# A change to a kernel

A Trainium2 kernel in raw Bass. Each change is traced through the code before it is run; then its result is given, and at the end why.

## The inputs

From the reference program:

~~~python
D_MODEL = 1024
BATCH = 1
SEQ = 256
DEPTH = 2
D_MIX = D_MODEL
D_FF = 2816
NSA_HEADS = 8
NSA_KV_GROUPS = 2
NSA_HEAD_DIM = 64
NSA_GROUP_SIZE = NSA_HEADS // NSA_KV_GROUPS
NSA_OUT = NSA_HEADS * NSA_HEAD_DIM
NSA_KV_DIM = NSA_KV_GROUPS * NSA_HEAD_DIM
CMP_BLOCK = 32
CMP_STRIDE = 16
SLC_BLOCK = 64
SLC_TOPK = 8
WINDOW = 512
Q_BLOCK = 128
POOL_WINDOWS = (2, 4, 8, 16)
POOL_GROUPS = 4
POOL_GROUP_DIM = 64
POOL_DIM = POOL_GROUPS * POOL_GROUP_DIM
GLA_HEADS = 4
GLA_KEY_DIM = 32
GLA_VAL_DIM = 64
GLA_GATE_RANK = 16
GLA_TAU = 16.0
GLA_CHUNK = 64
GLA_QK = GLA_HEADS * GLA_KEY_DIM
GLA_OUT = GLA_HEADS * GLA_VAL_DIM
IN_SPLITS = (NSA_OUT, NSA_KV_DIM, NSA_KV_DIM, NSA_KV_DIM, NSA_KV_DIM, NSA_KV_DIM, NSA_KV_DIM,
             3 * NSA_HEADS, POOL_DIM, GLA_QK, GLA_QK, GLA_OUT, GLA_GATE_RANK, GLA_OUT)
D_IN = NSA_OUT + 6 * NSA_KV_DIM + 3 * NSA_HEADS + POOL_DIM + 2 * GLA_QK + 2 * GLA_OUT + GLA_GATE_RANK
ALPHA = (2.0 * DEPTH) ** 0.25
LN_EPS = 1e-5
def setup_inputs(seed=0):
    out = dict(first_inputs(seed))
    for name, value in second_inputs(seed + 1).items():
        if name != "x":
            out[name + "_2"] = value
    return out
def setup_inputs(seed=0):
    import zlib
    import numpy as np
    out = dict(_drawn_inputs(seed))
    spreads = {}
    factors = {'cmp_pe': 3.684,
     'gla_ba': 3.363,
     'gla_norm_g': 3.501,
     'ada_b_2': 2.834,
     'ln_mix_b_2': 3.331,
     'ln_ffn_g_2': 8.388,
     'ln_ffn_b_2': 9.415,
     'mlstm_conv_b_2': 4.379,
     'mlstm_norm_w_2': 35.122,
     'mlstm_skip_2': 42.294,
     's5_lambda_re_2': 64.0,
     's5_lambda_im_2': 54.36,
     's5_b_re_2': 47.824,
     's5_b_im_2': 63.448,
     's5_c_re_2': 63.232,
     's5_c_im_2': 49.792,
     's5_log_dt_2': 40.752,
     's5_b_glu_2': 23.86,
     'ln_mix_g_2': 3.007}
    for name, (base, spread) in spreads.items():
        noise = np.random.default_rng([zlib.crc32(name.encode()), seed]).standard_normal(out[name].shape)
        drawn = base * np.exp(spread * noise) if base else spread * noise
        out[name] = __import__('jax').numpy.asarray(drawn.astype(out[name].dtype))
    for name, factor in factors.items():
        out[name] = (out[name] * factor).astype(out[name].dtype)
    return out
~~~

## The kernel

This version passes the check below. Parts that the changes do not touch are left out, as marked.

~~~python
from contextlib import ExitStack
import numpy as np
import concourse.bass as bass
from concourse import mybir
F32 = mybir.dt.float32
F32R = mybir.dt.float32r
U32 = mybir.dt.uint32
ALU = mybir.AluOpType
ACT = mybir.ActivationFunctionType
AX_X = mybir.AxisListType.X
P = 128
SEQ = 256
NT = SEQ // P
D = 1024
KD = D // P
DEPTH = 2
D_FF = 2816
CHUNK = 512
# ... lines 19 to 26 left out
HEADS, HD, GROUPS = 8, 64, 2
# ... lines 28 to 31 left out
GLA_H, GLA_K, GLA_V, GLA_CHUNK, GLA_TAU = 4, 32, 64, 64, 16.0
# ... lines 33 to 39 left out
ML_INNER, ML_HEADS, ML_CONV, QKV_BLOCK = 2 * D, 4, 4, 4
# ... lines 41 to 44 left out
EXPERTS = 8
# ... lines 46 to 48 left out
def shape_constants():
# ... lines 50 to 79 left out
    parts["experts"] = np.tile(np.arange(EXPERTS)[None, :], (P, 1))
    at, cols, start = {}, [], 0
    for name, a in parts.items():
        a = np.asarray(a, np.float32)
        at[name] = (start, a.shape[1])
        cols.append(a)
        start += a.shape[1]
    return at, np.ascontiguousarray(np.concatenate(cols, 1))
class Count:
    def __init__(self, sem):
        self.sem, self.value = sem, 0
# ... lines 91 to 97 left out
        self.sem, self.names = sem, list(names)
        self.at = {n: i + 1 for i, n in enumerate(self.names)}
# ... lines 100 to 105 left out
    def after(self, name, rep=0):
# ... lines 107 to 109 left out
        self.slot, self.landed, self.over, self.before = slot, landed, over, before
class Ring:
# ... lines 112 to 114 left out
    def take(self, slot=None, dmas=1, over=None):
        if slot is None:
            slot = self.next
            self.next = (slot + 1) % SLOTS
        self.landed[slot][0] += 16 * dmas
        if over is None:
            self.uses[slot] += 1
            over = self.freed[slot], self.uses[slot]
        before, self.over[slot] = self.over[slot], [over, over]
        return Panel(slot, self.landed[slot][0], over, [b for i, b in enumerate(before) if b is not None and b not in before[:i]])
    def take_place(self, place, over):
        slot, at = divmod(place, 2)
        self.landed[slot][at] += 16
        before, self.over[slot][at] = self.over[slot][at], over
# ... lines 129 to 131 left out
        self.place, self.landed, self.before = place, landed, before
# ... lines 133 to 145 left out
def build_program(nc, A, out, const_at, upto=None):
    stages = STAGES if upto is None else STAGES[:STAGES.index(upto) + 1]
    with ExitStack() as ctx:
        program(nc, A, out, const_at, stages, ctx)
def program(nc, A, out, const_at, stages, ctx):
    def sb(name, shape, dt=F32):
        return ctx.enter_context(nc.sbuf_tensor(name, shape, dt))
    def sem(name):
        return ctx.enter_context(nc.semaphore(name))
# ... lines 155 to 161 left out
    x = sb("x", [P, NT, D])
    lnp = sb("lnp", [P, 3, D])
# ... lines 164 to 182 left out
    router = sb("router", [P, KD, EXPERTS])
    mod_col = sb("mod_col", [P, DEPTH, 6, KD])
    gate_dram = nc.dram_tensor("gate_rows", [4, D], F32, kind="Internal").ap()
    ARENA = 18480
    places = (("ring", [P, SLOTS, SLOT]), ("tail", [P, HALF]), ("xT", [P, KD, SEQ]), ("z", [P, NT, D]), ("arena", [P, ARENA]))
    with ExitStack() as named:
        ring, tail, xT, z, arena = (named.enter_context(nc.sbuf_tensor(n, shape, F32)) for n, shape in places)
    ring_r, tail_r, xT_r, z_r, arena_r = (sb(n + "_r", shape, F32R) for n, shape in places)
    class Carve:
        def __init__(self, start=0, end=ARENA, of=None):
            self.at, self.end, self.of = start, end, arena if of is None else of
        def take(self, *dims, parts=P):
            n = int(np.prod(dims))
            v = self.of[0:parts, self.at:self.at + n]
            self.at += n
            assert self.at <= self.end, (self.at, self.end)
            if len(dims) == 1:
                return v
            names = "abcd"[:len(dims)]
            return v.rearrange(f"p ({' '.join(names)}) -> p {' '.join(names)}", **dict(zip(names[1:], dims[1:])))
    cv = Carve()
    cols_a_nat = cv.take(P)
    cols_b_nat = cv.take(P)
    lam_nat = cv.take(P, parts=96)
    dt_nat = cv.take(2, parts=96)
    pe_nat = cv.take(DEPTH * 2, 2, HD, parts=CMP_BLOCK)
    ring_landed = [sem(f"ring_landed{i}") for i in range(SLOTS + 1)]
    half_landed = [sem(f"half_landed{i}") for i in range(SLOTS - 1)]
    ring_freed = [sem(f"ring_freed{i}") for i in range(SLOTS + 1)]
    x_landed, consts_landed, params_landed = sem("x_landed"), sem("consts_landed"), sem("params_landed")
    params_clear = sem("params_clear")
    mix_params_landed, second_params_landed = sem("mix_params_landed"), sem("second_params_landed")
    param_rows = sem("param_rows")
    param_cols = sem("param_cols")
    param_ready = sem("param_ready")
    dve_step, act_step, pool_step = sem("dve_step"), sem("act_step"), sem("pool_step")
    lnp_landed = sem("lnp_landed")
    first_tile_done = sem("first_tile_done")
    acc_done = sem("acc_done")
    var_ready, std_ready = sem("var_ready"), sem("std_ready")
    x_ready = sem("x_ready")
    x_turned, xT_ready = sem("x_turned"), sem("xT_ready")
    upper_ready, lower_ready, halves_used = sem("upper_ready"), sem("lower_ready"), sem("halves_used")
    xh_ready, xl_ready = sem("xh_ready"), sem("xl_ready")
    act_ready, h_ready = sem("act_ready"), sem("h_ready")
    h_turned, hT_ready, hL_ready = sem("h_turned"), sem("hT_ready"), sem("hL_ready")
    ada_landed = [sem(f"ada_landed{j}") for j in range(2)]
    ada_ready, mod_done, mod_ready, gate_row_ready, gate_stored = (
        sem("ada_ready"), sem("mod_done"), sem("mod_ready"), sem("gate_row_ready"), sem("gate_stored"))
    b_landed, c_landed, bias_landed = sem("b_landed"), sem("c_landed"), sem("bias_landed")
    route_done, routed, route_exp = sem("route_done"), sem("routed"), sem("route_exp")
    chosen, ranked, over_ready = sem("chosen"), sem("ranked"), sem("over_ready")
    pick_ready, gathered, xg_ready = sem("pick_ready"), sem("gathered"), sem("xg_ready")
# ... lines 236 to 241 stand in the diff
    six = range(6)
    mixP = Events(sem("mix_pe"), ["ga", "gqk", "pre", "gv", "gr", "q0", "q1", "kdT", "at", "kskw", "dS", "vs", "vwgl", "kcvc",
                                  "gla0", "gla1", "s0", "s1", "cmp1", "t0", "t1", "v0", "s2", "v1", "s3", "cmp2", "sc",
                                  "t2", "u", "s4", "v2", "pool1", "t3", "pool2", "v3", "s5", "pcT", "oC", "t4", "oc0",
                                  "v4", "t5", "oc1", "wo0"])
    mixA = Events(sem("mix_act"), ["ga", "abs", "ex", "ln1", "eb", "enb", "ekd", "sr", "q0", "q1", "kdT", "kskw", "vs", "vw",
                                   "gates", "sq0", "sq1", "ss_std", "e0", "e1", "pT0", "pT1", "g1", "e2", "e3", "pT2",
                                   "pc_exp", "u", "pool1", "pT3", "e4", "pool2", "pcT", "oC", "oT0", "pT4", "e5", "pT5",
                                   "oT1"])
    mixV = Events(sem("mix_dve"), ["gqk", "gl_v", "gl_b", "gl_dd", "gv", "gl_kd", "at", "s_blk", "zc", "ss", "m0", "m1", "oC0",
                                   "oC1", "p0", "p1", "pT0", "pT1", "m2", "g1rep", "m3", "kcT", "vblk", "p2", "pc_bias",
                                   "pc_sub", "pT2", "p3", "pc", "m4", "pT3", "p4", "m5", "pT4", "p5", "pT5"])
    mixG = Events(sem("mix_pool"), ["zeros", "sr"])
    eight = range(8)
    turned = [f"{t}{i}" for t in range(NT) for i in range(4)]
    mlP = Events(sem("ml_pe"), [f"in{j}" for j in range(9)] + ["reps"] + [f"in{j}" for j in range(9, 16)] +
                 ["gates", "v0", "v1", "gsel"] + [f"v{j}" for j in range(2, 8)] + ["F"] + [f"q{j}" for j in six] +
                 ["abc", "q6", "q7", "S0", "S1", "T0", "T1"] + [f"n{j}" for j in eight] + [f"h{i}" for i in turned] +
                 ["wo0", "wo1", "wo2"])
    mlA = Events(sem("ml_act"), ["up0", "up1", "xh0", "xh1"] + [n for j in eight for n in (f"up{j + 2}", f"in{j}")] +
                 [n for j in range(8, 16) for n in (f"up{j + 2}", f"in{j}", f"xc{j - 8}") if n not in ("up16", "up17")] +
                 ["parts", "abs", "ex", "ln1"] + [f"q{j}" for j in eight] +
                 ["E0", "E1", "em", "T0", "T1", "skip0", "hstd0", "skip1", "skip2", "skip3", "hstd1"])
    mlV = Events(sem("ml_dve"), ["lo0", "xl0", "xl1", "lo1", "bd_v", "spread"] +
                 [n for j in eight for n in (f"lo{j + 2}", f"conv{j}")] +
                 ["lo10", "gate_fold", "lo11", "qk_fold"] + [f"lo{j}" for j in range(12, 16)] + ["bd_q", "v0", "v1", "v2", "gts"] +
                 [f"v{j}" for j in range(3, 8)] +
                 ["logf", "diag", "am0", "am1", "m0", "m1", "sd0", "sd1", "mv0", "hn0", "hs00", "hs01", "hs02", "hs03",
                  "mv1", "hn1", "hs10", "hs11", "hs12", "hs13"])
    mlG = Events(sem("ml_pool"), ["zeros"] + [f"y{i}" for i in turned])
    S5_UNITS = 2 * KD
    def s5_pe_order():
        names = []
        for n in range(S5_UNITS + 4):
            if n < S5_UNITS:
# ... lines 277 to 347 left out
    def landed_half(pn, e=None):
        slot, at = divmod(pn.place, 2)
        n = pn.landed if e is None else e * STRIDE["landed"][slot][at] + pn.landed
        return (ring_landed, half_landed)[at][slot], n
    def place(pn, of=None):
        slot, at = divmod(pn.place, 2)
        return (ring if of is None else of)[:, slot, at * HALF:(at + 1) * HALF]
# ... lines 355 to 361 left out
    def load_half(sp, pn, src, e=None):
        if pn.before is not None:
            freed, n = pn.before
            sp.wait_ge(freed, n if e is None else e * FFN_HALVES + n)
# ... lines 366 to 396 left out
    def mix_params_sp(sp):
# ... lines 398 to 405 left out
        for i in range(2):
            half = slice(i * HD, (i + 1) * HD)
# ... lines 408 to 471 left out
    def modulate(eng, q, i):
# ... lines 473 to 475 left out
        for k in range(4):
            dst, src = xT[:, 4 * b + k, t * P:(t + 1) * P], psum[:, i, k * P:(k + 1) * P]
            scale, shift = (mod_col[:, l, 3 * w + v, 4 * b + k:4 * b + k + 1] for v in (1, 0))
            if eng is nc.scalar:
# ... lines 480 to 489 left out
    def split_xT_dve(dve, q, t):
        for b in range(2):
            i = 2 * t + b
            part = slice(4 * b, 4 * b + 4), slice(t * P, (t + 1) * P)
            dve.wait_ge(xT_ready, 4 * q + i + 1)
            dve.tensor_tensor(xT_r[:, part[0], part[1]], psum[:, i, :].rearrange("p (k n) -> p k n", k=4),
                              xh[:, t, part[0], :], ALU.subtract).then_inc(xl_ready, 1)
# ... lines 497 to 499 left out
    def split_u_dve(dve, n, t):
        part = slice(t * P, (t + 1) * P)
        dve.wait_ge(xh_ready, NT * n + t + 1)
        dve.tensor_tensor(xT_r[:, :, part], xT[:, :, part], xh[:, t, :, :], ALU.subtract).then_inc(xl_ready, 2)
# ... lines 504 to 522 left out
    def ln_dve(dve, step, m, source, ready, between=None, measured=None, own=None):
        half = m in (0, 2, 3, 5)
# ... lines 525 to 527 left out
        def residual(t):
            if own is not None:
# ... lines 530 to 539 left out
        def statistics(t):
            if own is None:
# ... lines 542 to 545 left out
        def center(t):
            dve.scalar_tensor_tensor(z[:, t, :], z[:, t, :], mv[:, t, 0:1], lnp[:, 0, :], ALU.subtract,
# ... lines 548 to 556 left out
        statistics(0)
        dve.wait_ge(lnp_landed, lnp_count(m))
        dve.wait_ge(var_ready, NT * m + 1)
        center(0)
        scale(0)
        if between is not None:
            between()
        dve.wait_ge(*ready[1])
        residual(1)
        statistics(1)
        if measured is not None:
            measured()
        dve.wait_ge(var_ready, NT * m + 2)
        center(1)
        scale(1)
    def ln_act(act, m, t):
        half = m in (0, 2, 3, 5)
        if m == 0 and t == 0:
            act.wait_ge(param_rows, 1)
        act.wait_ge(var_ready, NT * m + t + 1)
        act.activation(std[:, t:t + 1], mv[:, t, 1:2], ACT.Sqrt,
                       bias=eps[:, 0:1] if half else eps[:, 1:2]).then_inc(std_ready, 1)
    def acc(t, half=None):
        if half is None:
            return psum[:, 4 + 2 * t:6 + 2 * t, :].rearrange("p b n -> p (b n)")
        return psum[:, 4 + 2 * t + half, :]
    FFN_OF = {0: 0, 2: 1, 3: 2, 5: 3, 7: 4}
    cv = Carve(of=arena_r)
    hT = cv.take(FT, SEQ)
    hTl = cv.take(FT, SEQ)
    cv = Carve(cv.at)
    act_g = cv.take(2, CHUNK)
    h = cv.take(2, CHUNK)
    ada_acc = cv.take(CHUNK)
    ada_w = cv.take(2, KD, CHUNK // 2)
    ada_w_end = cv.at
# ... lines 593 to 600 stand in the diff
    cv = Carve(of=arena_r)
    hT_slots, hTl_slots = cv.take(FT, P), cv.take(FT, P)
    xg = cv.take(KD, P)
# ... lines 604 to 613 stand in the diff
            self.n = key if isinstance(key, int) else None
            runs = key if e is None else e + 5
            self.halves = runs * FFN_HALVES
            self.first = key * NG if e is None else e * (NC * tiles) + 5 * NG
            self.hT, self.hTl = (hT, hTl) if tiles == NT else (hT_slots, hTl_slots)
        def next(self):
            return Pass(self.key, self.tiles, self.e + 1)
        def x_parts(self, k, t):
            if self.tiles == 1:
                return xg[:, k, :], xgl[:, k, :]
            return xh[:, t, k, :], xT_r[:, k, t * P:(t + 1) * P]
        def h_parts(self, f, t):
            return self.hT[:, f, t * P:(t + 1) * P], self.hTl[:, f, t * P:(t + 1) * P]
        def banks(self, c, t):
            b = 2 * self.tiles * ((c + 1) % 2) + 2 * t
            return psum[:, b, :], psum[:, b + 1, :]
        def groups(self, c):
            return self.first + self.tiles * (c + 1)
        def before(self, g, lag=2):
            v = self.first + (g - lag + 1)
            return v if not isinstance(v, int) or v > 0 else None
    def half_of(i):
        if i < UP_HALVES:
            c, j = divmod(i, 4)
            return ("g", c, j) if j < (2 if c < NC - 1 else 1) else ("u", c, j - (2 if c < NC - 1 else 1))
        return "d", 2 * (i - UP_HALVES), 0
    def ffn_sp(sp, key, wg, wu, wd, e=None):
        for i in range(FFN_HALVES):
            kind, c, j = half_of(i)
            if kind == "d":
                src = rows(wd)[:, c:c + 2, :]
            else:
                c0, w = CHUNKS[c]
                k = slice(j * KD // 2, (j + 1) * KD // 2) if c < NC - 1 else slice(0, KD)
                src = rows(wg if kind == "g" else wu)[:, k, c0:c0 + w]
            load_half(sp, PN[key, i], src, e)
# ... lines 650 to 655 left out
    def ffn_pe(pe, r):
# ... lines 657 to 726 left out
        def last_halves():
            q = [q for q in FFN_OF if FFN_OF[q] == r.n][0]
            last = range(FFN_HALVES - UPPERS, FFN_HALVES)
            for t in range(tiles):
                for i in last:
# ... lines 732 to 734 left out
                    up_ = upper[i % UPPERS].rearrange("p (f n) -> p f n", n=D)
                    low = place(PN[key, i], ring_r).rearrange("p (f n) -> p f n", n=D)
                    for f in range(2):
                        if t == 1 and (i, f) == (FFN_HALVES - 1, 1):
                            turn_x(pe, q + 1, 0)
                        for half in range(2):
                            cols = slice(half * CHUNK, (half + 1) * CHUNK)
                            mm = three(acc(t, half), r.h_parts(f0 + f, t), up_[:, f, cols], low[:, f, cols],
# ... lines 743 to 747 left out
        def half_down(i):
# ... lines 749 to 751 left out
            up_ = upper[i % UPPERS].rearrange("p (f n) -> p f n", n=D)
            low = low.rearrange("p (f n) -> p f n", n=D)
# ... lines 754 to 758 left out
            for f, t, half in products:
                cols = slice(half * CHUNK, (half + 1) * CHUNK)
                mm = three(acc(t, half), r.h_parts(f, t), up_[:, f - f0, cols],
                           low[:, f - f0, cols], f == 0, f == FT - 1)
# ... lines 763 to 786 left out
        has_mod = r.n is not None and r.n < 4
        for i in range(FFN_HALVES):
            if i < UP_HALVES and i % 4 == 0:
                c = i // 4
                if tiles == NT and e is not None and c == 0:
# ... lines 792 to 801 left out
            if r.n is not None and i < 3:
                if i == 0:
                    opening()
            elif r.n is not None and i >= FFN_HALVES - UPPERS:
# ... lines 806 to 827 left out
    def upper_act(act, r, i):
        act.wait_ge(*landed_half(PN[r.key, i], r.e))
        before = PN[r.key, "upper"][i // 2].before if r.e is None and i < UPPERS else []
        if before and before[0][0] is not halves_used:
            for b in before:
                act.wait_ge(*b)
        elif r.e is not None or r.key * FFN_HALVES + i >= UPPERS:
            act.wait_ge(halves_used, r.halves + (i - UPPERS + 1))
        act.copy(upper[i % UPPERS], place(PN[r.key, i])).then_inc(upper_ready, 1)
    def lower_dve(dve, r, i):
        raw, low = place(PN[r.key, i]), place(PN[r.key, i], ring_r)
        dve.wait_ge(upper_ready, r.halves + (i + 1))
        dve.tensor_tensor(low, raw, upper[i % UPPERS], ALU.subtract).then_inc(lower_ready, 1)
# ... lines 841 to 846 left out
    def ffn_act(act, r):
        tiles = r.tiles
        def silu(c):
            w = CHUNKS[c][1]
            for t in range(tiles):
                g = tiles * c + t
                v = r.before(g)
                if v is not None:
# ... lines 855 to 864 left out
        for i in range(FFN_HALVES):
            if i + 2 < FFN_HALVES:
                if i > 0 or r.n is None:
                    upper_act(act, r, i + 2)
            elif r.e is not None:
                with act.If(r.e < EXPERTS - 1):
# ... lines 871 to 883 left out
    def ffn_dve(dve, step, r):
        tiles = r.tiles
        def hidden(c):
# ... lines 887 to 889 left out
            for t in range(tiles):
                g = tiles * c + t
                v = r.before(g)
                if v is not None:
# ... lines 894 to 897 left out
        def lower_h(c):
            nf = CHUNKS[c][1] // P
            for t in range(tiles):
                part = slice(4 * c, 4 * c + nf), slice(t * P, (t + 1) * P)
                dve.wait_ge(hT_ready, r.first + (tiles * c + t + 1))
                dve.tensor_tensor(r.hTl[:, part[0], part[1]],
                                  r.banks(c, t)[0][:, 0:nf * P].rearrange("p (f n) -> p f n", f=nf),
                                  r.hT[:, part[0], part[1]], ALU.subtract).then_inc(hL_ready, 1)
        has_mod = r.n is not None and r.n < 4
        for i in range(FFN_HALVES):
            if i == UP_HALVES - 1 and r.e is None:
                lower_h(NC - 2)
            if i + 2 < FFN_HALVES:
                if i > 0 or r.n is None:
                    lower_dve(dve, r, i + 2)
            elif r.e is not None:
                with dve.If(r.e < EXPERTS - 1):
                    lower_dve(dve, r.next(), i + 2 - FFN_HALVES)
            if i - 1 in GATE_END and GATE_END[i - 1] > 0 or i == UP_HALVES + 1:
                c = GATE_END[i - 1] - 1 if i - 1 in GATE_END else NC - 1
                if i != UP_HALVES - 1 or r.e is not None:
# ... lines 919 to 959 left out
        v, part = divmod(a, 2)
# ... lines 961 to 992 left out
    cv = Carve()
# ... lines 994 to 1026 left out
    cv = Carve(cv.at, of=arena_r)
# ... lines 1028 to 1031 left out
    def bank(i):
        return psum[:, i, :]
    def mix_sp(sp, l):
# ... lines 1035 to 1048 left out
        for i in range(2):
            pn = PN["mix", l, "out", i]
            cols = slice(i * CHUNK, (i + 1) * CHUNK)
            attended = A["w_out"][l][0:NSA, cols].rearrange("(g r d) n -> g d r n", g=GROUPS, r=REP)
            dst = panel(pn, KD, CHUNK)
            load_panel(sp, pn, [(dst[g * HD:(g + 1) * HD, 0:REP, :], attended[g]) for g in range(GROUPS)] +
                       [(dst[:, REP:KD, :], rows(A["w_out"][l])[:, REP:KD, cols])])
# ... lines 1056 to 1058 left out
    def group_rows(g):
        return slice(g * HD, (g + 1) * HD)
# ... lines 1061 to 1063 left out
    def mix_pe(pe, l, q):
# ... lines 1065 to 1102 left out
        def values(i):
# ... lines 1104 to 1106 left out
            cols = slice(r0 * P, (r0 + nr) * P)
            for kt in range(t + 1):
                for g in range(GROUPS):
                    from_ = g * CHUNK + kt * nr * P
                    mm = pe.matmul(bank(1 + 2 * t)[group_rows(g), cols], vv[:, b, kt, g * HD:(g + 1) * HD],
# ... lines 1112 to 1149 left out
        for t in range(NT):
            for hh in range(GLA_H):
                part = slice(hh * GLA_K, (hh + 1) * GLA_K)
# ... lines 1153 to 1160 left out
        for n, dst in enumerate((half(5, 1), half(4, 0), half(5, 0))):
            part = slice((n % 2) * GLA_CHUNK, (n % 2 + 1) * GLA_CHUNK)
# ... lines 1163 to 1175 left out
        for t in range(NT):
            dst = half(1 + 2 * t, 0)
            for n in (2 * t, 2 * t + 1):
                part = slice((n % 2) * GLA_CHUNK, (n % 2 + 1) * GLA_CHUNK)
# ... lines 1180 to 1360 left out
    def mix_dve(dve, step, l):
        def link(ins):
            ins.then_inc(*step.one())
            dve.wait_ge(*step.now())
# ... lines 1365 to 1372 left out
        link(dve.scalar_tensor_tensor(gl_min, gl_min, 0.0, gl_abs, ALU.min, ALU.subtract))
# ... lines 1374 to 1376 left out
        dve.tensor_tensor(gl_ekd.rearrange("p (n c) -> p n c", c=GLA_CHUNK),
                          b4[:, :, GLA_CHUNK - 1:GLA_CHUNK].to_broadcast([P, 4, GLA_CHUNK]), b4, ALU.subtract)\
# ... lines 1379 to 1394 left out
        for n, (of, first) in enumerate(((5, SEQ), (4, 0), (5, 0))):
            for hh in range(GLA_H):
                part, cols = slice(hh * GLA_K, (hh + 1) * GLA_K), slice(hh * GLA_V, (hh + 1) * GLA_V)
                dS = bank(of)[part, first:first + SEQ][:, cols]
                if n == 0:
                    ins = dve.tensor_copy(s_blk[part, 1, cols], dS)
                else:
                    ins = dve.scalar_tensor_tensor(s_blk[part, n + 1, cols], s_blk[part, n, cols],
# ... lines 1403 to 1421 left out
        gate = gates[:, :, :].rearrange("p t (g r b) -> p t b g r", b=3, g=GROUPS)
# ... lines 1423 to 1427 left out
        def probs(i):
# ... lines 1429 to 1433 left out
            link(dve.tensor_tensor(w, w, gate[:, t, 1 + b, :, r0:r0 + nr], ALU.mult))
# ... lines 1435 to 1481 left out
        dve.tensor_tensor(pcf, pcf, pc_max.unsqueeze(2).to_broadcast([P, NT * HEADS, CMP_STRIDE]), ALU.subtract)\
# ... lines 1483 to 1493 left out
        link(dve.tensor_tensor(each, each, gate[:, :, 0, :, :], ALU.mult))
# ... lines 1495 to 1513 left out
    cv = Carve()
# ... lines 1515 to 1552 left out
    def mlstm_sp(sp):
# ... lines 1554 to 1557 left out
        for i in range(4):
            pn = PN["ml", "out", i]
            load_panel(sp, pn, [(panel(pn, 4, D), rows(A["mlstm_w_out_2"][0])[:, 4 * i:4 * i + 4, :])])
    ml_upper = [ring_r[:, 3, c0:c0 + HALF].rearrange("p (k n) -> p k n", k=KD) for c0 in (0, HALF)]
    ml_xh = tail_r[:, :].rearrange("p (k n) -> p k n", k=KD)
    def ml_half(j, of=None):
        w = (ring if of is None else of)[:, PN["ml", "in", j // 2].slot, :].rearrange("p (k n) -> p k n", k=KD)
# ... lines 1565 to 1574 left out
    def ml_lower_dve(dve, j):
        dve.wait_ge(*mlA.after(f"up{j}"))
        dve.tensor_tensor(ml_half(j, ring_r), ml_half(j), ml_upper[j % 2], ALU.subtract).then_inc(*mlV.inc(f"lo{j}"))
    def ml_split_act(act):
# ... lines 1579 to 1581 left out
        for b in range(2):
            part = slice(4 * b, 4 * b + 4)
            act.copy(ml_xh[:, part, :], xT[:, part, :]).then_inc(*mlA.inc(f"xh{b}"))
    def ml_split_dve(dve):
        for b in range(2):
            part = slice(4 * b, 4 * b + 4)
            dve.wait_ge(*mlA.after(f"xh{b}"))
            dve.tensor_tensor(xT_r[:, part, :], xT[:, part, :], ml_xh[:, part, :], ALU.subtract)\
               .then_inc(*mlV.inc(f"xl{b}"))
    def mlstm_pe(pe):
# ... lines 1592 to 1598 left out
        def repeat_rows():
            pe.wait_ge(second_params_landed, NSECOND[0])
            pe.wait_ge(*mlV.after("spread"))
# ... lines 1602 to 1607 left out
        for j in range(2 * NP2):
# ... lines 1609 to 1611 left out
            for i in range(2):
                cols, dst_i = slice(i * P, (i + 1) * P), dst[:, i * SEQ:(i + 1) * SEQ]
                for k in range(KD):
                    if j == 0 and i == 0 and k % 4 == 0:
                        pe.wait_ge(*mlA.after(f"xh{k // 4}"))
                    pe.matmul(dst_i, low[:, k, cols], ml_xh[:, k, :], start=k == 0, stop=False)
                    pe.matmul(dst_i, ml_upper[j % 2][:, k, cols], ml_xh[:, k, :], start=False, stop=False)
                for k in range(KD):
                    if j == 0 and i == 0 and k % 4 == 0:
                        pe.wait_ge(*mlV.after(f"xl{k // 4}"))
                    mm = pe.matmul(dst_i, ml_upper[j % 2][:, k, cols], xT_r[:, k, :], start=False, stop=k == KD - 1)
# ... lines 1623 to 1626 left out
        for which, src in enumerate((xc, xm)[::-1]):
            for ct in range(ML_T):
# ... lines 1629 to 1632 left out
                rows_ = slice(32 * (ct % 4), 32 * (ct % 4 + 1))
# ... lines 1634 to 1706 left out
        def mixed_out(t, i):
# ... lines 1708 to 1710 left out
            for k in range(4):
                for half in range(2):
                    mm = pe.matmul(ml_acc(t)[:, half * CHUNK:(half + 1) * CHUNK], xc[:, 4 * i + k, t * P:(t + 1) * P],
                                   panel(pn, 4, D)[:, k, half * CHUNK:(half + 1) * CHUNK],
# ... lines 1715 to 1780 left out
    def mlstm_dve(dve, step):
        bd_q, diag, sd, sdT = ml_scratch()
        def link(ins):
            ins.then_inc(*step.one())
            dve.wait_ge(*step.now())
# ... lines 1786 to 1797 left out
        ins.then_inc(*mlV.inc("spread"))
# ... lines 1799 to 1850 left out
        dve.scalar_tensor_tensor(logf[:, :, :], gts[:, :, ML_HEADS:], 0.0, logf[:, :, :], ALU.min, ALU.subtract)\
# ... lines 1852 to 1855 left out
        link(dve.tensor_tensor(ml_a[:, :, :], gts[:, :, 0:ML_HEADS], f_ps, ALU.subtract))
# ... lines 1857 to 1891 left out
        def normalized(t, ins):
# ... lines 1893 to 1898 left out
            for hh in range(ML_HEADS):
                ins = dve.tensor_scalar(hn[:, t, hh * ML_HD:(hh + 1) * ML_HD], bank(VALUE_BANKS[t * ML_HEADS + hh]),
                                        ml_mv[:, t, hh, 0:1], ml_rs[:, t, hh:hh + 1], ALU.subtract, ALU.mult)
# ... lines 1902 to 1921 left out
    def mlstm_pool(pool, step):
        pool.memset(gate_fold[:, :, :, :], 0.0).then_inc(*mlG.inc("zeros"))
        for t in range(NT):
            for i in range(4):
                pool.wait_ge(*mlV.after(f"hs{t}{i}"))
                own = slice(4 * i, 4 * i + 4), slice(t * P, (t + 1) * P)
# ... lines 1928 to 1931 left out
    cv = Carve()
# ... lines 1933 to 1937 left out
    phase = Carve(y_end).take(QUAD, SEQ)
    sig = arena[:, 2048:4096].rearrange("p (i n) -> p i n", n=CHUNK)
    glu_xh = arena_r[:, 0:2048].rearrange("p (k n) -> p k n", n=SEQ)
    glu_hi = [arena_r[:, c0:c0 + HALF].rearrange("p (k n) -> p k n", n=CHUNK) for c0 in (10240, 4096, 6144, 8192)]
    glu_ones = arena_r[0:1, 17000:17000 + P]
    bias_hi, bias_low = tail_r[0:1, :], arena_r[0:1, y_end - HALF:y_end]
    y_row = y_sum[:, :, :].rearrange("p t d -> p (t d)")
# ... lines 1945 to 1950 left out
    cv = Carve(ada_w_end)
# ... lines 1952 to 1955 left out
        for i, part in enumerate(("re", "im")):
# ... lines 1957 to 1967 left out
    def s5_discrete_dve(dve, step):
        def link(ins):
            ins.then_inc(*step.one())
            dve.wait_ge(*step.now())
# ... lines 1972 to 1974 left out
        link(dve.tensor_scalar(l_t2, l_t1, ROUND, ROUND, ALU.add, ALU.subtract))
        dve.tensor_tensor(turn, l_t1, l_t2, ALU.subtract).then_inc(*s5V.inc("turn"))
# ... lines 1977 to 1982 left out
        link(dve.tensor_scalar(l_cos, l_cos, 1.0, None, ALU.subtract))
        link(dve.tensor_tensor(l_sin, l_sin, l_mag, ALU.mult))
        for out_, p_, q_, op in ((l_kr, l_re, l_im, ALU.add), (l_ki, l_im, l_re, ALU.subtract)):
# ... lines 1986 to 1989 left out
            else:
                link(dve.tensor_tensor(out_, l_t2, l_t1, ALU.subtract))
            link(dve.tensor_tensor(out_, out_, l_den, ALU.mult))
    def s5_scale_b_dve(dve, step):
        def link(ins):
            ins.then_inc(*step.one())
            dve.wait_ge(*step.now())
# ... lines 1997 to 1999 left out
        for part in range(2):
            dve.tensor_tensor(b_t1, kr, b_nat[:, part, :, :], ALU.mult)
            link(dve.tensor_tensor(b_t2, ki, b_nat[:, 1 - part, :, :], ALU.mult))
            link(dve.tensor_tensor(b_t1, b_t1, b_t2, ALU.add if part else ALU.subtract))
# ... lines 2004 to 2012 left out
    def s5_unit(n):
        k, u = divmod(n, 2)
        return k, rot[:, k % 2, :, 2 * u:2 * u + 2, :], slice(2 * u, 2 * u + 2)
    def both(r):
        return r.unsqueeze(1).to_broadcast([P, 2, 2, SEQ])
    def s5_sp(sp):
        sp.wait_ge(*s5P.after("bt3"))
        for i, part in enumerate(("re", "im")):
# ... lines 2021 to 2026 left out
        for i in range(4):
            h_, value = divmod(i, 2)
            c0 = (1 - value) * D + h_ * CHUNK
# ... lines 2030 to 2045 left out
    def s5_act(act, step):
# ... lines 2047 to 2063 left out
        def place_c(k):
# ... lines 2065 to 2069 left out
            for g in range(2):
                own = slice(g * S5_P, (g + 1) * S5_P)
# ... lines 2072 to 2104 left out
    def gelu(act, half):
        k1 = KD // 2 * (half + 1)
        act.wait_ge(*s5V.after(f"y{k1 - 1}"))
        part = slice(k1 - KD // 2, k1)
# ... lines 2109 to 2113 left out
    def glu_place(i, of):
        pn = PN["s5", "glu", i // 2]
        return of[:, pn.slot, (i % 2) * HALF:(i % 2 + 1) * HALF].rearrange("p (k n) -> p k n", n=CHUNK)
    def glu_high(i):
        return glu_hi[2 * (i // 2 % 2) + i % 2]
    def glu_upper_act(act, i, freed):
        if freed is not None:
# ... lines 2121 to 2123 left out
    def glu_lower_dve(dve, i):
        dve.wait_ge(*s5A.after(f"up{i}"))
        dve.tensor_tensor(glu_place(i, ring_r), glu_place(i, ring), glu_high(i), ALU.subtract).then_inc(*s5V.inc(f"low{i}"))
    def gate_sig(act, h_, t):
        act.wait_ge(*s5P.after(f"gate{h_}{t}"))
        act.wait_ge(*s5G.after(f"x{S5_UNITS - 1}"))
        act.activation(sig[:, 2 * h_ + t, :], bank(4 * h_ + 2 * t + 1), ACT.Sigmoid).then_inc(*s5A.inc(f"sig{h_}{t}"))
    def s5_dve(dve, step):
# ... lines 2132 to 2136 left out
        def angle(k):
            dve.wait_ge(*s5A.after(f"phase{k}"))
            dve.scalar_tensor_tensor(phase, whole, ROUND, phase, ALU.subtract, ALU.subtract).then_inc(*s5V.inc(f"angle{k}"))
# ... lines 2140 to 2142 left out
        for n in range(S5_UNITS):
# ... lines 2144 to 2155 left out
            dve.tensor_tensor(bu[:, 0, :, :], by_cos[:, 1, :, :], bu[:, 0, :, :], ALU.subtract).then_inc(*s5V.inc(f"in{n}"))
# ... lines 2157 to 2169 left out
        def low_x(half):
            part = slice(KD // 2 * half, KD // 2 * (half + 1))
            dve.wait_ge(*s5A.after(f"xh{half}"))
            dve.tensor_tensor(xT_r[:, part, :], xT[:, part, :], glu_xh[:, part, :], ALU.subtract).then_inc(*s5V.inc(f"xl{half}"))
# ... lines 2174 to 2179 left out
        dve.tensor_tensor(bias_low, z_row[0:1, :], bias_hi, ALU.subtract).then_inc(*s5V.inc("bias_low"))
# ... lines 2181 to 2187 left out
    def gated_dve(dve, step, h_, t):
        def link(ins):
            ins.then_inc(*step.one())
            dve.wait_ge(*step.now())
        cols = slice(h_ * CHUNK, (h_ + 1) * CHUNK)
        gate, total = sig[:, 2 * h_ + t, :], z[:, t, cols]
        dve.wait_ge(*s5A.after(f"sig{h_}{t}"))
        link(dve.tensor_tensor(gate, gate, lnp[:, 2, cols], ALU.mult))
        dve.wait_ge(*s5P.after(f"val{h_}{t}"))
        link(dve.tensor_tensor(total, bank(4 * h_ + 2 * t), gate, ALU.mult))
        link(dve.scalar_tensor_tensor(total, x[:, t, cols], ALPHA, total, ALU.mult, ALU.add))
# ... lines 2199 to 2208 left out
    def s5_pe(pe):
        _, prods = s5_states()
        def outputs(k):
# ... lines 2212 to 2215 left out
            for i, v in enumerate((0, 1, 1, 2)):
                for j in range(QUAD):
                    own_rows = slice(32 * j, 32 * j + 32)
# ... lines 2219 to 2229 left out
        def inputs(n):
# ... lines 2231 to 2233 left out
            for j in (2 * u, 2 * u + 1):
                own_rows = slice(32 * j, 32 * j + 32)
# ... lines 2236 to 2247 left out
        def value(p, t, half, x_low, w_low, first=False):
            of = xT_r if x_low else glu_xh
            w = glu_place(2 * p + half, ring_r) if w_low else glu_high(2 * p + half)
            for k in range(KD // 2):
                pe.matmul(glu_sum(p, t), of[:, KD // 2 * half + k, t * P:(t + 1) * P], w[:, k, :],
                          start=first and k == 0, stop=False)
        def biased(p, t):
            h_, is_value = divmod(p, 2)
            c0 = (1 - is_value) * D + h_ * CHUNK
            pe.wait_ge(*s5V.after("bias_low"))
            pe.matmul(glu_sum(p, t), glu_ones, bias_hi[:, c0:c0 + CHUNK], start=False, stop=False)
            pe.matmul(glu_sum(p, t), glu_ones, bias_low[:, c0:c0 + CHUNK], start=False, stop=True)\
              .then_inc(*s5P.inc(f"{('gate', 'val')[is_value]}{h_}{t}"))
# ... lines 2261 to 2289 left out
                for half in range(2):
                    pe.wait_ge(*s5V.after(f"low{2 * p + half}"))
                    value(p, t, half, False, True)
                biased(p, t)
    r_logit, r_rest, r_eq, r_one, r_two, r_sel, r_cum = (route[:, :, 8 * i:8 * i + 8] for i in range(7))
    r_v1, r_v2, r_at, r_e, r_w1, r_w2, r_total = (route[:, :, 64 + i:65 + i] for i in range(7))
    r_rank = route[:, :, 72:72 + EXPERTS + 1]
    wide = [P, NT, EXPERTS]
    def route_pe(pe, q):
        pe.wait_ge(second_params_landed, NSECOND[0])
        for t in range(NT):
            if t > 0:
                turn_x(pe, q, t)
            pe.wait_ge(xT_ready, 4 * q + 2 * (t + 1))
            for k in range(KD):
                mm = pe.matmul(bank(4 + t)[:, 0:EXPERTS], xT[:, k, t * P:(t + 1) * P], router[:, k, :],
                               start=k == 0, stop=k == KD - 1)
        mm.then_inc(route_done, 1)
        pe.wait_ge(chosen, 1)
        pe.matmul(bank(6)[:, 0:EXPERTS], const("upto"), r_sel[:, 0, :], start=True, stop=True)
        pe.matmul(bank(6)[:, EXPERTS:2 * EXPERTS], ones, r_sel[:, 0, :], start=True, stop=False)
        pe.matmul(bank(6)[:, EXPERTS:2 * EXPERTS], const("upto"), r_sel[:, 1, :], start=False, stop=True)
        for t in range(NT):
            mm = pe.matmul(bank(6)[:, 2 * EXPERTS:3 * EXPERTS], ones, r_sel[:, t, :], start=t == 0, stop=t == NT - 1)
        mm.then_inc(ranked, 1)
    def route_act(act):
        act.wait_ge(routed, 1)
        act.activation(r_e, r_e, ACT.Exp).then_inc(route_exp, 1)
    def route_dve(dve, step):
        def link(ins):
            ins.then_inc(*step.one())
            dve.wait_ge(*step.now())
        def largest(values, v, one):
            link(dve.tensor_reduce(v, values, AX_X, ALU.max))
            link(dve.tensor_tensor(r_eq, values, v.to_broadcast(wide), ALU.is_ge))
            link(dve.scalar_tensor_tensor(r_eq, numbers, -float(EXPERTS), r_eq, ALU.add, ALU.mult))
# ... lines 2326 to 2334 stand in the diff
            ins = dve.tensor_copy(r_logit[:, t, :], bank(4 + t)[:, 0:EXPERTS])
        link(ins)
        largest(r_logit, r_v1, r_one)
        link(dve.scalar_tensor_tensor(r_rest, r_one, -3e38, r_logit, ALU.mult, ALU.add))
        largest(r_rest, r_v2, r_two)
        dve.tensor_tensor(r_e, r_v2, r_v1, ALU.subtract).then_inc(routed, 1)
        dve.tensor_tensor(r_sel, r_one, r_two, ALU.add).then_inc(chosen, 1)
        dve.wait_ge(ranked, 1)
        dve.wait_ge(chosen, 1)
        counts = bank(6)[:, 0:2 * EXPERTS].rearrange("p (t e) -> p t e", t=NT)
        link(dve.tensor_tensor(r_cum, counts, r_sel, ALU.mult))
        link(dve.tensor_scalar(r_rank[:, :, 0:EXPERTS], r_cum, 1.0, None, ALU.subtract))
        link(dve.tensor_reduce(r_total[:, 0, :], bank(6)[:, 2 * EXPERTS:3 * EXPERTS], AX_X, ALU.max))
        dve.tensor_scalar(over[:, :], r_total[0:1, 0, :], float(P), None, ALU.is_gt).then_inc(over_ready, 1)
        pick_dve(dve, 0)
        dve.wait_ge(route_exp, 1)
        link(dve.tensor_scalar(r_w1, r_e, 1.0, None, ALU.add))
        link(dve.reciprocal(r_w1, r_w1))
        link(dve.tensor_tensor(r_w2, r_e, r_w1, ALU.mult))
        dve.tensor_tensor(r_one, r_one, r_w1.to_broadcast(wide), ALU.mult)
        link(dve.tensor_tensor(r_two, r_two, r_w2.to_broadcast(wide), ALU.mult))
        dve.tensor_tensor(expert_gate[:, :, :], r_one, r_two, ALU.add).then_inc(moe_added, 1)
        dve.wait_ge(moe_added, 1)
    def slots_used_up(eng):
        eng.wait_ge(over_ready, 1)
        return eng.value_load(over[0:1, 0:1], min_val=0, max_val=1)
    def pick_dve(dve, e):
        slots = const("steps")[:, 0:P]
        for t in range(NT):
            rank = r_rank[:, t, e:e + 1] if isinstance(e, int) else r_rank[:, t, bass.ds(e, 1)]
            ins = dve.tensor_scalar(pick[:, t, :], slots, rank, None, ALU.is_equal)
        ins.then_inc(pick_ready, 1)
# ... lines 2367 to 2374 stand in the diff
        if not isinstance(e, int):
            pe.wait_ge(spread_copied, e)
        for k in range(KD):
            for t in range(NT):
                mm = pe.matmul(bank(6 + k // 4)[:, (k % 4) * P:(k % 4 + 1) * P], x[:, t, k * P:(k + 1) * P], pick[:, t, :],
                               start=t == 0, stop=t == NT - 1)
        mm.then_inc(gathered, 1)
    def gathered_dve(dve, e):
        dve.wait_ge(gathered, e + 1)
        for k in range(KD):
            ins = dve.tensor_scalar(xu[:, k, :], bank(6 + k // 4)[:, (k % 4) * P:(k % 4 + 1) * P],
                                    mod_col[:, 1, 4, k:k + 1], mod_col[:, 1, 3, k:k + 1], ALU.mult, ALU.add)
        ins.then_inc(xu_ready, 1)
    def gathered_act(act, e):
        act.wait_ge(xu_ready, e + 1)
        act.copy(xg[:, :, :], xu[:, :, :]).then_inc(xgh_ready, 1)
    def gathered_lower_dve(dve, e):
# ... lines 2392 to 2409 stand in the diff
        for t in range(NT):
            mm = pe.transpose(bank(6)[:, t * P:(t + 1) * P], spread[:, t, :], ident)
        mm.then_inc(spread_turned, 1)
    def copy_spread(act, e):
        act.wait_ge(spread_turned, e + 1)
        act.copy(scatter, bank(6)[:, 0:NT * P]).then_inc(spread_copied, 1)
    def expert_pe(pe, e):
        pe.wait_ge(xg_ready, e + 1)
        ffn_pe(pe, Pass("moe", 1, e))
    def last_scatter_pe(pe):
        pe.wait_ge(xg_ready, EXPERTS + 1)
        for half in range(2):
            scatter_pe(pe, EXPERTS, half)
    def expert_act(act, e):
        r = Pass("moe", 1, e)
        ffn_act(act, r)
        for half in range(2):
            act.wait_ge(*((half_done, e + 1) if half == 0 else (halves_used, r.halves + FFN_HALVES)))
            act.copy(y_part[:, half * 512:(half + 1) * 512], acc(0, half)).then_inc(half_copied, 1)
    def expert_dve(dve, step, e):
        r = Pass("moe", 1, e)
        spread_dve(dve, e)
# ... lines 2432 to 2437 stand in the diff
        for t in range(NT):
            ins = dve.scalar_tensor_tensor(y_sum[:, t, :], acc(t), expert_gate[:, t, bass.ds(e, 1)], y_sum[:, t, :],
                                           ALU.mult, ALU.add)
        ins.then_inc(moe_added, 1)
        dve.wait_ge(moe_added, e + 2)
    ACC_READY = {0: (halves_used, FFN_HALVES), 1: (acc_done, 1), 2: (halves_used, 2 * FFN_HALVES),
                 3: (halves_used, 3 * FFN_HALVES), 4: (acc_done, 2), 5: (halves_used, 4 * FFN_HALVES), 6: (acc_done, 3),
                 7: (halves_used, 5 * FFN_HALVES)}
    SUMS = {"mix": mix_acc, "mls": ml_acc}
    LAST_Q = max([int(s[2:]) + 1 for s in stages if s.startswith("ln")], default=0)
    def ffn_weights(n):
        if n < 4:
            return A["ffn_wg"][n // 2, n % 2], A["ffn_wu"][n // 2, n % 2], A["ffn_wd"][n // 2, n % 2]
        return A["ffn_w13_2"][0][:, 0:D_FF], A["ffn_w13_2"][0][:, D_FF:2 * D_FF], A["ffn_w2_2"][0]
    block = ctx.enter_context(nc.Block())
    @block.sync
    def _(sp):
        start_sp(sp)
        for st in stages:
            if st.startswith("ffn"):
                ffn_sp(sp, int(st[3:]), *ffn_weights(int(st[3:])))
            elif st.startswith("mix"):
                mix_sp(sp, int(st[3:]))
            elif st == "mlstm":
                mlstm_sp(sp)
            elif st == "s5":
                s5_sp(sp)
            elif st == "moe":
                for slot in range(3):
                    for b in MOE_BEFORE[slot]:
                        sp.wait_ge(*b)
                with sp.Fori(0, EXPERTS) as e:
                    w13 = A["moe_w13_2"][0, e]
                    ffn_sp(sp, "moe", w13[:, 0:D_FF], w13[:, D_FF:2 * D_FF], A["moe_w2_2"][0, e], e)
        sp.wait_ge(x_ready, NT * LAST_Q)
        sp.dma_start(out.rearrange("b (t p) d -> p (b t) d", p=P), x[:, :, :]).then_inc(out_stored, 16)
# ... lines 2474 to 2496 left out
    def _(act):
# ... lines 2498 to 2501 left out
        for st, earlier, later in zip(stages, [""] + stages, stages[1:] + [""]):
# ... lines 2503 to 2554 left out
            elif st == "moe":
# ... lines 2556 to 2558 left out
                with act.If(slots_used_up(act) < 1):
                    gathered_act(act, 0)
                    with act.Fori(0, EXPERTS) as e:
                        expert_act(act, e)
                with act.Else():
                    for t in range(NT):
                        split_u_act(act, 1, t)
                    with act.Fori(0, EXPERTS) as e:
                        ffn_act(act, Pass("moe", NT, e))
    @block.vector
    def _(dve):
        step = Count(dve_step)
        start_dve(dve)
        for st, earlier, later in zip(stages, [""] + stages, stages[1:] + [""]):
# ... lines 2573 to 2582 left out
            elif st.startswith("ln"):
                m = int(st[2:])
                if later.startswith("ffn"):
# ... lines 2586 to 2594 left out
                    ln_dve(dve, step, m, SUMS.get(earlier[:3], acc), [(first_tile_done, m + 1), ACC_READY[m]],
# ... lines 2596 to 2602 left out
                elif m in ACC_READY:
                    ln_dve(dve, step, m, acc, [(first_tile_done, m + 1), ACC_READY[m]])
                elif m == 8:
                    ln_dve(dve, step, m, None, [s5V.after("low7")] * NT, own=lambda t: gated_dve(dve, step, 1, t))
                else:
                    ln_dve(dve, step, m, lambda t: y_sum[:, t, :], [(moe_added, EXPERTS + 2)] * NT)
# ... lines 2609 to 2622 left out
            elif st == "moe":
                route_dve(dve, step)
                ffn_begin_dve(dve, Pass("moe", 1, 0))
                with dve.If(slots_used_up(dve) < 1):
                    gathered_dve(dve, 0)
                    gathered_lower_dve(dve, 0)
                    with dve.Fori(0, EXPERTS) as e:
                        expert_dve(dve, step, e)
                    for half in range(2):
                        scattered_dve(dve, EXPERTS, half)
                with dve.Else():
                    for t in range(NT):
                        split_u_dve(dve, 1, t)
                    with dve.Fori(0, EXPERTS) as e:
                        ffn_dve(dve, step, Pass("moe", NT, e))
                        moe_add(dve, e)
                    dve.memset(r_rank, -1.0).then_inc(moe_added, 1)
    @block.tensor
    def _(pe):
        start_pe(pe)
        q = 0
        for st, earlier, later in zip(stages, [""] + stages, stages[1:] + [""]):
# ... lines 2645 to 2663 left out
            elif st == "moe":
                route_pe(pe, q)
                with pe.If(slots_used_up(pe) < 1):
                    pe.wait_ge(over_ready, 1)
                    gather_pe(pe, 0)
                    with pe.Fori(0, EXPERTS) as e:
                        expert_pe(pe, e)
                    last_scatter_pe(pe)
                with pe.Else():
                    pe.wait_ge(xl_ready, 4 * 6)
                    with pe.Fori(0, EXPERTS) as e:
# ... lines 2675 to 2681 left out
def prepare(nc, inputs, upto=None):
# ... lines 2683 to 2687 left out
    out = nc.dram_tensor("out", (1, SEQ, D), F32, kind="ExternalOutput").ap()
# ... lines 2689 to 2697 left out
~~~

## The check

Each version is built for the chip and then run in the instruction-level simulator with its race detector on. The run must end, and the outputs must be finite and agree with the reference within bounds. A version can fail by a data race, a semaphore race, a deadlock, NaN or inf, wrong values, a read of memory that it has not written, or a refusal by the build. The simulator fills memory that was never written with NaN and refuses most reads of bytes that still belong to an earlier tile.

## Change 1, to the kernel above

~~~diff
--- before.py
+++ after.py
@@ -236,6 +236,7 @@
     xu_ready, xgh_ready = sem("xu_ready"), sem("xgh_ready")
     spread_ready, spread_turned, spread_copied = sem("spread_ready"), sem("spread_turned"), sem("spread_copied")
     half_done, half_copied, scattered = sem("half_done"), sem("half_copied"), sem("scattered")
+    half_lowered = sem("half_lowered")
     moe_added = sem("moe_added")
     out_stored = sem("out_stored")
     NPARAM, NMIX, NSECOND = [0], [0], [0]
@@ -593,8 +594,10 @@
     cv = Carve(ada_w_end - 2 * HALF)
     y_sum = cv.take(NT, D)
     y_end = cv.at
-    expert_gate = cv.take(NT, EXPERTS)
+    late_gate = cv.take(NT, EXPERTS + 1)
+    expert_gate = late_gate[:, :, 1:]
     route = cv.take(NT, 128)
+    y_low_at = cv.at
     gate_row = lnp[0:1, 2, :].rearrange("p (a n) -> p a n", a=2)
     xh = z_r[:, :, :].rearrange("p t (k n) -> p t k n", k=KD)
     upper = [ring_r[:, 3, 0:HALF], ring_r[:, 3, HALF:], tail_r[:, :]]
@@ -604,10 +607,12 @@
     xu = Carve(cv.at).take(KD, P)
     xgl = cv.take(KD, P)
     cv = Carve(cv.at)
-    scatter = cv.take(NT * P)
     pick = cv.take(NT, P)
     spread = cv.take(NT, P)
+    cv = Carve(cv.at, of=arena_r)
+    scatter = cv.take(NT * P)
     y_part = cv.take(D)
+    y_low = Carve(y_low_at, of=arena_r).take(D)
     class Pass:
         def __init__(self, key, tiles=NT, e=None):
             self.key, self.tiles, self.e = key, tiles, e
@@ -2326,9 +2331,11 @@
             link(dve.tensor_reduce(r_at, r_eq, AX_X, ALU.min))
             link(dve.scalar_tensor_tensor(one, numbers, -float(EXPERTS), r_at.to_broadcast(wide), ALU.add, ALU.is_equal))
         numbers = const("experts").unsqueeze(1).to_broadcast(wide)
-        dve.memset(scatter, 0.0)
-        dve.memset(y_part, 0.0).then_inc(half_copied, 2)
-        dve.memset(y_sum[:, :, :], 0.0)
+        dve.memset(late_gate[:, :, 0:1], 0.0)
+        link(dve.memset(y_sum[:, :, :], 0.0))
+        dve.tensor_copy(scatter, y_sum[:, 0, 0:NT * P])
+        dve.tensor_copy(y_low, y_sum[:, 1, :])
+        dve.tensor_copy(y_part, y_sum[:, 1, :]).then_inc(half_lowered, 2)
         dve.memset(r_rank, -1.0)
         dve.wait_ge(route_done, 1)
         for t in range(NT):
@@ -2367,8 +2374,7 @@
     def spread_dve(dve, e):
         slots = const("steps")[:, 0:P]
         for t in range(NT):
-            ins = dve.tensor_scalar(spread[:, t, :], slots, r_rank[:, t, bass.ds(e, 1)], expert_gate[:, t, bass.ds(e, 1)],
-                                    ALU.is_equal, ALU.mult)
+            ins = dve.tensor_scalar(spread[:, t, :], slots, r_rank[:, t, bass.ds(e, 1)], None, ALU.is_equal)
         ins.then_inc(spread_ready, 1)
     def gather_pe(pe, e):
         pe.wait_ge(pick_ready, e + 1)
@@ -2392,18 +2398,24 @@
         dve.wait_ge(xgh_ready, e + 1)
         dve.tensor_tensor(xgl[:, :, :], xu[:, :, :], xg[:, :, :], ALU.subtract).then_inc(xg_ready, 1)
     def scatter_pe(pe, e, half):
-        pe.wait_ge(half_copied, 2 * e + (half + 1))
-        for t in range(NT):
-            mm = pe.matmul(bank((6, 4)[half] + t), scatter[:, t * P:(t + 1) * P], y_part[:, half * 512:(half + 1) * 512],
-                           start=True, stop=True)
+        pe.wait_ge(half_lowered, 2 * e + (half + 1))
+        for t in range(NT):
+            for part in (y_part, y_low):
+                mm = pe.matmul(bank((6, 4)[half] + t), scatter[:, t * P:(t + 1) * P], part[:, half * 512:(half + 1) * 512],
+                               start=part is y_part, stop=part is y_low)
         mm.then_inc(scattered, 1)
     def scattered_dve(dve, e, half):
         dve.wait_ge(scattered, 2 * e + (half + 1))
         for t in range(NT):
             part = y_sum[:, t, half * 512:(half + 1) * 512]
-            ins = dve.tensor_tensor(part, part, bank((6, 4)[half] + t), ALU.add)
+            gate = late_gate[:, t, e:e + 1] if isinstance(e, int) else late_gate[:, t, bass.ds(e, 1)]
+            ins = dve.scalar_tensor_tensor(part, bank((6, 4)[half] + t), gate, part, ALU.mult, ALU.add)
         if half == 1:
             ins.then_inc(moe_added, 1)
+    def lower_y_dve(dve, e, half):
+        cols = slice(half * 512, (half + 1) * 512)
+        dve.wait_ge(half_copied, 2 * e + (half + 1))
+        dve.tensor_tensor(y_low[:, cols], acc(0, half), y_part[:, cols], ALU.subtract).then_inc(half_lowered, 1)
     def turn_spread(pe, e):
         pe.wait_ge(moe_added, e + 2)
         pe.wait_ge(spread_ready, e + 1)
@@ -2432,6 +2444,8 @@
         dve.wait_ge(gathered, e + 1)
         pick_dve(dve, e + 1)
         ffn_dve(dve, step, r)
+        for half in range(2):
+            lower_y_dve(dve, e, half)
         dve.wait_ge(moe_added, e + 2)
     def moe_add(dve, e):
         dve.wait_ge(halves_used, (e + 6) * FFN_HALVES)
~~~

### Trace

1. The hunks in order.
 - One new semaphore, `half_lowered`.
 - `late_gate` is [NT, 9], `expert_gate` becomes its columns 1 to 8, and `y_low_at` marks the end of `route`.
 - `pick` and `spread` stay fp32. `scatter` and `y_part` move to the F32R view `arena_r`. `y_low`, 1024 wide, starts at `y_low_at`.
 - `route_dve` zeroes gate column 0 and `y_sum`, then copies zeros to `scatter`, `y_low` and `y_part`, and raises `half_lowered` by 2.
 - `spread_dve` drops the gate factor.
 - `scatter_pe` waits on `half_lowered` and accumulates two products per bank (6, 7 or 4, 5).
 - `scattered_dve` multiplies by `late_gate[e]`.
 - `lower_y_dve` is new, reads banks 4 and 5, and is called twice at the end of `expert_dve`.

2. Addresses in fp32 elements. FT is 2816/128 = 22. `hT` and `hTl` end at 11264, `act_g` at 12288, `h` at 13312, `ada_acc` at 13824 and `ada_w` at 17920. The HALF definition is left out; `tail` as two 1024-wide rows of weights gives 2048. So `y_sum` is 13824 to 15872, `late_gate` ends at 15890, `route` at 16146, and `y_low` at 17170. That is below ARENA, 18480. All starts are even and multiples of 4 bytes.

3. The lower area: slot buffers end at 5632, `xg` at 6656, `xgl` at 7680. `pick` is 7680 to 7936, `spread` to 8192, `scatter` to 8448, `y_part` to 9472. The old layout also ended at 9472 and had `y_part` at 8448. There is no overlap among live expert buffers.

4. Does `y_low` hit something still live at the start of routing? `phase` is 15872 to 16896 and `glu_ones` is 17000 to 17128, both from the s5 stage. `gated_dve` waits for `s5P.after(f"val{h_}{t}")`, the increment on the last bias matmul that reads `glu_ones`, and for `sig`. ACT raised `sig` after waiting for the last `s5G` `x` event. These come before the routing code on the vector queue. The `ada_w` users belong to runs below 4, much earlier. During the experts, `act_g` and `h` end at 13312, and nothing printed reaches 16146. The new `scatter` place, 8192, is inside an old `glu_hi` buffer, read by the same finished PE products. No race is seen.

5. Initial values. `link(dve.memset(y_sum...))` waits for completion before the copies read `y_sum`, so no stale read occurs. Shapes are 256 to 256 and 1024 to 1024. The earlier gate memset sits ahead in the FIFO. The last copy carries the increment of 2, and the two copies before it precede it on the same queue. The F32R matmul operands are all written through F32R views: `scatter` by `tensor_copy` and `act.copy`, `y_part` by the same, `y_low` by `tensor_copy` and `tensor_tensor`. A rounding-producer rule, if the build has one, is met.

6. Semaphore values. `scatter_pe(e, half)` waits for 2e + half + 1.
 - e = 0: 1 and 2, met by the initial 2.
 - e = 1: 3 and 4, produced by `lower_y_dve(0, 0)` and `(0, 1)`.
 - e = 4: 9 and 10, produced by expert 3.
 - Final e = 8: 17 and 18, from expert 7.
 `half_copied` lost its initial 2; does its waiter match? `lower_y_dve` waits for 2e + half + 1, and ACT gives 1, 2 in expert 0 and 15, 16 in expert 7. Exact. Only ACT raises the one and only DVE raises the other. A further waiter on `half_copied` in left-out lines cannot be checked.

7. Could the tail of `expert_dve` deadlock? DVE waits at half 1 for ACT, and ACT waits for `halves_used` at `r.halves + FFN_HALVES`, PE's full use of this expert's weights. What PE still needs from DVE, such as lowered halves and hidden values, is issued inside `ffn_dve` or ahead of it, already passed. PE's next need of the new semaphore is `scatter_pe(e + 1)`, in its next iteration, because that product needs expert e's output. The cycle is open.

8. PSUM. In `lower_y_dve` half 0, DVE reads bank 4 after ACT's copy of bank 4; ACT may then read bank 5. Different banks are clean in the Trainium skill's PSUM rules. DVE reads bank 5 only after `half_copied` 2e + 2. Could PE overwrite bank 4 or 5 early in expert e + 1? With one tile, `banks` gives 0 to 3. Gather, turn and scatter half 0 use 6 and 7. Scatter half 1 waits for 2(e+1)+2, after both DVE reads. The down products share banks 4 and 5 with scatter half 1 and must follow its readout. `turn_spread` waits for `moe_added` e + 2, which that readout gives. Its exact place is left out.

9. Reuse in SBUF. ACT overwrites `y_part` half 0 in expert e + 1 only after `half_done`, given by PE behind the scatter reads. Those waited for `half_lowered`, so DVE's read of `y_part` is also past. `y_low` is rewritten by DVE only after `half_copied`, which follows the same PE reads. `scatter` is rewritten after `spread_turned`, and PE turned after `moe_added`, past `scattered`. PE is also ordered behind ACT's `scatter` copy through DVE: the ACT copy precedes ACT's `y_part` copy, DVE waited for that, and PE waits for DVE.

10. The gate index. Scatter e carries expert e − 1, whose gate is `expert_gate[e-1]`, which is `late_gate[e]`. For e = 0 it is the zero column, times a zero product. For e = 8, column 8 is the last of 9. `expert_gate` is written before the wait `moe_added` ≥ 1, ahead of any reader. Removing the gate from `spread` leaves a one-hot, so the gate is applied once. `moe_add` in the other branch still reads the right columns.

11. Values and legality. `start` is true at `y_part`, `stop` at `y_low`, each once per bank. The banks of t = 0 and 1 differ, so no group clears another. The output is 512 columns, one bank. A one-hot is exact after rounding, and high plus residual retains nearly all of fp32 y. `scalar_tensor_tensor` has one PSUM tensor input and SBUF partners from partition 0; the subtraction in `lower_y_dve` likewise. Unused slots carry finite values times zero.

12. The end count: `moe_added` gets 1, then nine scattered increments, making 10 = `EXPERTS + 2`. The other branch gives 1 + 8 + 1.

13. Weighing: no fault was found. The riskiest new access is the late DVE read of banks 4 and 5, closed by `pe.wait_ge(half_lowered, 2 * e + (half + 1))`. The remaining doubt is in left-out waits on `half_copied` and placement inside the FFN loops. The forecast is a pass.

Verdict before the run: it passes the check (chance of passing: 85 in 100).

### Result

The version passed the check. It also gave the right result on a Trainium2 chip.

## Why change 1 passed

A near version read memory that it had not written, or went out of bounds:

~~~text
RuntimeError: Attempt to read data for sbuf tensor arena_r (id: 39) accessed memory that's potentially conflicting with
  - arena (line 189, 
~~~

From that version to this one:

~~~diff
--- before.py
+++ after.py
@@ -610,5 +610,4 @@
     pick = cv.take(NT, P)
     spread = cv.take(NT, P)
-    to_scatter = cv.at
     cv = Carve(cv.at, of=arena_r)
     scatter = cv.take(NT * P)
@@ -2334,7 +2333,8 @@
         numbers = const("experts").unsqueeze(1).to_broadcast(wide)
         dve.memset(late_gate[:, :, 0:1], 0.0)
-        dve.memset(arena[:, y_low_at:y_low_at + D], 0.0)
-        dve.memset(arena[:, to_scatter:to_scatter + NT * P + D], 0.0).then_inc(half_lowered, 2)
-        dve.memset(y_sum[:, :, :], 0.0)
+        link(dve.memset(y_sum[:, :, :], 0.0))
+        dve.tensor_copy(scatter, y_sum[:, 0, 0:NT * P])
+        dve.tensor_copy(y_low, y_sum[:, 1, :])
+        dve.tensor_copy(y_part, y_sum[:, 1, :]).then_inc(half_lowered, 2)
         dve.memset(r_rank, -1.0)
         dve.wait_ge(route_done, 1)
~~~

The risky place is the seeding of the scatter operands in `route_dve`. `scatter`, `y_part` and `y_low` are carved from `arena_r`, the F32R tensor laid over the same bytes as `arena`. `scatter_pe` for e = 0 reads them before any expert has produced a y, so their zeros must come from the seed.

This version seeds them under the name that is read: `dve.tensor_copy(scatter, y_sum[:, 0, 0:NT * P])`, and the same for `y_low` and `y_part`. The source is zeroed first by `link(dve.memset(y_sum[:, :, :], 0.0))`, whose wait keeps the copies from reading it early. The last copy raises `half_lowered` by 2, which meets PE's first waits, 1 and 2.

The near version zeroed the ranges by `dve.memset(arena[:, y_low_at:y_low_at + D], 0.0)` and a like line at `to_scatter`. The bytes held zeros, but they belonged to `arena`. Its message says a read of `arena_r` conflicts with `arena`; the reader is likely the first `scatter_pe` matmul, as the message names no instruction.

The deciding rule, that for most reads in the simulator overlaid bytes must have been last written under the tensor that reads them, comes from the message and the checker's ownership check.

The trace in hindsight. Step 5 decided it: "all written through F32R views" is the fact the near version lacked. The step ties it to a possible rounding rule in the build and not to which tensor owns the bytes, and step 13 ranks the late read of banks 4 and 5 as riskier.

Recounted: `y_low` ends at 17170, `y_part` at 9472, the waits end at 18 and 16, `moe_added` at 10.

Step 2 rests on the left-out value of HALF, step 4 on QUAD and step 8 on the unseen place of `turn_spread`. In step 5 the last copy's increment also covers the first two copies, which precede it on the same queue. The pass in the simulator and the right result on the chip show no harm in the runs made.

To carry over. When operands move to a second tensor laid over the same bytes, check that every first write, zero seeds included, goes through the tensor that is read, and that a seed copied from fresh zeros waits for them.
